# A change to a kernel

A Trainium2 kernel in raw Bass. Each change is traced through the code before it is run; then its result is given, and at the end why.

## The inputs

From the reference program:

~~~python
D_MODEL = 1024
BATCH = 1
SEQ = 512
DEPTH = 1
N_BRANCH = 4
BR_WIDTH = 512
CONV_K = 4
NORM_EPS = 1e-6
GDN_HEADS = 4
GDN_DK = 128
GDN_DV = 128
GDN_CHUNK = 64
GLA_HEADS = 4
GLA_DK = 64
GLA_DV = 128
GLA_LOWRANK = 16
GLA_GATE_NORMALIZER = 16.0
GLA_CHUNK = 64
SSD_HEADS = 8
SSD_HEADDIM = 64
SSD_STATE = 128
SSD_GROUPS = 2
SSD_CHUNK = 64
NSA_HEADS = 8
NSA_KV_HEADS = 2
NSA_HEADDIM = 64
CMP_BLOCK = 32
CMP_STRIDE = 16
SEL_BLOCK = 64
SEL_TOPK = 16
WINDOW = 512
NSA_QBLOCK = 64
FORCED_SCORE = 1e4
GDN_QK = GDN_HEADS * GDN_DK
GDN_V = GDN_HEADS * GDN_DV
GLA_K = GLA_HEADS * GLA_DK
GLA_V = GLA_HEADS * GLA_DV
SSD_INNER = SSD_HEADS * SSD_HEADDIM
SSD_BC = SSD_GROUPS * SSD_STATE
NSA_Q = NSA_HEADS * NSA_HEADDIM
NSA_KV = NSA_KV_HEADS * NSA_HEADDIM
D_IN = sum(w for _, w in IN_SPLITS)
F32 = jnp.float32
_first_inputs = first_inputs
_narrow_inputs = first_inputs
N_MEM = 256
ATTN_HEADS = 8
ATTN_HEAD_DIM = D_MODEL // 16
RET_HEADS = 4
RET_QK_DIM = D_MODEL // 16
def setup_inputs(seed=0):
    out = dict(first_inputs(seed))
    for name, value in second_inputs(seed + 1).items():
        if name != "x":
            out[name + "_2"] = value
    return out
def setup_inputs(seed=0):
    import zlib
    import numpy as np
    out = dict(_drawn_inputs(seed))
    spreads = {}
    factors = {'mem_2': 6.192,
     'norm_mix_w_2': 8.0,
     'attn_q_norm_w_2': 8.0,
     'attn_k_norm_w_2': 8.0,
     'ret_decay_f_2': 47.648,
     'ret_decay_b_2': 47.968,
     'ret_gn_w_2': 8.0,
     'norm_mem_w_2': 8.0,
     'norm_memkv_w_2': 8.0,
     'w_mq_2': 7.453,
     'w_mkv_2': 5.737,
     'mem_q_norm_w_2': 8.0,
     'mem_k_norm_w_2': 8.0,
     'w_mo_2': 5.932,
     'norm_moe_w_2': 8.0,
     'w_group_2': 3.023,
     'w_router_2': 2.929,
     'w_exp_gate_2': 2.768}
    for name, (base, spread) in spreads.items():
        noise = np.random.default_rng([zlib.crc32(name.encode()), seed]).standard_normal(out[name].shape)
        drawn = base * np.exp(spread * noise) if base else spread * noise
        out[name] = jnp.asarray(drawn.astype(out[name].dtype))
    for name, factor in factors.items():
        out[name] = (out[name] * factor).astype(out[name].dtype)
    return out
~~~

## The kernel

This version passes the check below. Parts that the changes do not touch are left out, as marked.

~~~python
import itertools
import math
from contextlib import ExitStack
import numpy as np
import concourse.bass as bass
from concourse import mybir
F32 = mybir.dt.float32
F32R = mybir.dt.float32r
I32 = mybir.dt.int32
U32 = mybir.dt.uint32
ALU = mybir.AluOpType
ACT = mybir.ActivationFunctionType
AX = mybir.AxisListType
P = 128
# ... lines 15 to 17 left out
NT = SEQ // P
# ... lines 19 to 37 left out
N_EXPERTS = 32
N_GROUPS = 4
FF = 512
SLOTS = 64
# ... lines 42 to 108 left out
    def up(self, by=1):
        self.n += by
        return self.sem, by
    def at(self, k):
        return self.sem, self.base + k
    def now(self):
        return self.sem, self.n
class Core:
# ... lines 117 to 140 left out
    def sb(self, stack, name, shape, dt=F32):
        self.uid += 1
        return stack.enter_context(self.nc.sbuf_tensor(f"{name}_{self.uid}", shape, dt))
    def ps(self, stack, name, shape=(P, SEQ), dt=F32):
        self.uid += 1
        return stack.enter_context(self.nc.psum_tensor(f"{name}_{self.uid}", list(shape), dt))
# ... lines 147 to 159 left out
def sum_of(nc, out, pairs):
    for n, (lhsT, rhs) in enumerate(pairs):
        last = nc.tensor.matmul(out, lhsT, rhs, start=(n == 0), stop=(n == len(pairs) - 1))
    return last
# ... lines 164 to 168 left out
def placed(core, name, offset, shape, dt=F32):
    core.uid += 1
    return core.nc.alloc_sbuf_tensor_at(f"{name}_{core.uid}", shape, dt, offset=core.work + offset)
class Dense:
    SLOTS, HIGHS, WIDTH = 3, 2, 3072
    def __init__(self, core, stack, units):
        self.core, self.units = core, units
        self.at = {name: n for n, (name, _) in enumerate(units)}
        self.ring = core.sb(stack, "unit_ring", [P, self.SLOTS, self.WIDTH])
        self.low = core.nc.alloc_sbuf_tensor_at("unit_low", [P, self.SLOTS, self.WIDTH], F32R,
                                                offset=core.nc.sbuf_base - self.SLOTS * self.WIDTH * 4)
        self.high = core.sb(stack, "unit_high", [P, self.HIGHS, self.WIDTH], F32R)
        self.tails = [core.nc.sbuf_base - (self.HIGHS - i) * self.WIDTH * 4 + 8 * KB for i in range(-self.SLOTS, self.HIGHS)]
        self.bank = [core.ps(stack, f"dense{b}") for b in range(2)]
# ... lines 183 to 188 left out
    def tail(self, i, name, shape, offset=0):
# ... lines 190 to 209 left out
        _, k, c = self.units[n][1][part]
# ... lines 211 to 227 left out
        now, self.pieces_left = self.pieces_left[:count], self.pieces_left[count:]
# ... lines 229 to 253 left out
    def fill(self, emit, after=None):
# ... lines 255 to 264 left out
    def channels(self, n, part, col, src, kd=KD, ntok=SEQ, after=None, chunks=None):
# ... lines 266 to 281 left out
    def channels_by_half(self, n, part, col, src, kd=KD, after=None, chunks=None):
# ... lines 283 to 369 left out
        _, token, b = bank_fill
        @self.core.section.vector
        def _(dve):
            dve.wait_ge(*token)
            read(dve, self.bank[b]).then_inc(*self.core.vfree.up())
# ... lines 375 to 377 left out
        _, token, b = bank_fill
        @self.core.section.scalar
        def _(act):
            act.wait_ge(*token)
            read(act, self.bank[b]).then_inc(*self.core.afree.up())
# ... lines 383 to 412 left out
        _, token, b = got
# ... lines 414 to 455 left out
def dense_z(core, ring, S, name, z, temps, halves=False):
# ... lines 457 to 514 left out
def dense_merge(core, ring, S, n, merged, temps, halves=False):
    nc = core.nc
    gated, added = core.sig("gate_tanh"), core.sig("branch_added")
    for i in range(4):
        unit = ring.at[f"merge{n}_{i}"]
        for c in range(2):
# ... lines 521 to 524 left out
            t, part = temps[:, gb], temps[:, 2 + gb]
# ... lines 526 to 545 left out
            if n:
                product, before = core.vfree.now(), S.pool_chunk.get(chunk)
                @core.section.gpsimd
                def _(pool):
# ... lines 550 to 552 left out
                    nc.gpsimd.tensor_tensor(merged[:, chunk, :], merged[:, chunk, :], part, ALU.add).then_inc(*added.up())
# ... lines 554 to 579 left out
def last_merge(core, ring, S, merged, held, temps):
# ... lines 581 to 586 left out
        _, token, b = ring.channels(unit, 0, chunk % 2 * P, S.hT)
        ring.round(3)
        at = b if chunk < 6 else None
        t, before = (temps[:, b], S.temp_free[b]) if chunk < 6 else (held[:, chunk - 4, :], held_free[chunk - 4])
# ... lines 591 to 601 left out
    def product(chunk):
        i = max(0, chunk // 2 - 1)
        unit = ring.at[f"merge3_branch{i}"]
        last = chunk in (3, 5, 7)
        _, token, b = ring.channels(unit, 0, (chunk if chunk < 4 else chunk % 2) * P, S.yT, kd=4, after=S.yT_ready)
# ... lines 607 to 609 left out
        part, part_free = temps[:, 2 + b], S.temp_free[2 + b]
        @core.section.vector
        def _(dve):
# ... lines 613 to 616 left out
            nc.vector.scalar_tensor_tensor(out=part, in0=t, scalar=1.0, in1=ring.bank[b][:], op0=ALU.add, op1=ALU.mult).then_inc(*core.vfree.up())
# ... lines 618 to 620 left out
        before = S.pool_chunk[chunk]
        @core.section.gpsimd
        def _(pool):
            pool.wait_ge(*taken)
            pool.wait_ge(*before)
            nc.gpsimd.tensor_tensor(merged[:, chunk, :], merged[:, chunk, :], part, ALU.add).then_inc(*added.up())
# ... lines 627 to 647 left out
def gdn_core(core, S, dec, y, qT, kT, vT, k, v, attnT, place, scratch):
    nc, ins, c = core.nc, core.ins, S.banks
    H, B = 4, 64
# ... lines 651 to 657 stand in the diff
    flat = [(qT[:, h, :], ("gdn_q%d" % (h // 2), h % 2)) for h in range(H)] + [(kT[:, h, :], ("gdn_k%d" % (h // 2), h % 2)) for h in range(H)]
    squared, summed = [], []
    def sum_squares(g):
        @section.tensor
        def _(pe):
            pe.wait_ge(*squared[g])
            S.take(pe, g % 2)
            nc.tensor.matmul(c[g % 2][:], core.ones, sq[:, g % 2, :], start=True, stop=True).then_inc(*products.up())
# ... lines 666 to 726 left out
            def _(act):
                act.wait_ge(*turned)
                nc.scalar.copy(dst, src).then_inc(*scalars.up())
# ... lines 730 to 732 left out
            def _(dve):
                dve.wait_ge(*turned)
                nc.vector.tensor_copy(dst, src).then_inc(*vectors.up())
# ... lines 736 to 749 left out
    def _(sp):
        at, _ = core.const_at["level0"]
        masks = ins["shape_constants"][:, at:at + 6 * P].rearrange("p (l n) -> p l n", n=P)
        for s in halves:
            sp.dma_start(level[s], masks[s, :, s]).then_inc(*core.dma.up(16))
            sp.dma_start(one_b[s], core.const("ident")[s, s]).then_inc(*core.dma.up(16))
    levels_landed = core.dma.now()
    scored, decayed = {}, {}
    def scores(t):
        rows, kk, qk = c[t % 2], c[2 + t % 2], c[4 + t % 2]
        tile = slice(t * P, (t + 1) * P)
        @section.tensor
        def _(pe):
            S.take(pe, t % 2, 2 + t % 2, 4 + t % 2)
            if t == 0:
# ... lines 765 to 771 stand in the diff
                last = nc.tensor.matmul(qk[:, h * P:(h + 1) * P], kT[:, h, tile], qT[:, h, tile], start=True, stop=True)
            last.then_inc(*products.up())
        got = products.now()
        dl, da, dq = (decays[t % 2][:, i, :] for i in range(3))
        before = decayed.get(t - 2)
        @section.vector
        def _(dve):
# ... lines 779 to 785 left out
            r, l, a = four(rows[:]), four(dl), four(da)
            link(nc.vector.tensor_tensor(l, strict[:].unsqueeze(1).to_broadcast([P, H, P]), r, ALU.subtract))
            link(nc.vector.tensor_tensor(a, causal[:].unsqueeze(1).to_broadcast([P, H, P]), r, ALU.add))
            link(nc.vector.tensor_tensor(l, l, hb(cum, t), ALU.add))
            nc.vector.tensor_tensor(a, a, hb(cum, t), ALU.subtract).then_inc(*vectors.up())
        spread = vectors.now()
        @section.scalar
        def _(act):
# ... lines 794 to 798 left out
            nc.scalar.activation(dq, rows[:], ACT.Exp).then_inc(*scalars.up())
# ... lines 800 to 802 left out
        def _(pool):
            q, l = qT[:, :, tile], four(dl)
            pool.wait_ge(*exped)
            nc.gpsimd.tensor_tensor(l, l, hb(beta, t), ALU.mult).then_inc(*pools.up())
# ... lines 807 to 810 left out
        dl, da, _ = (decays[t % 2][:, i, :] for i in range(3))
# ... lines 812 to 893 left out
    def update(j):
        lvl, t = jobs[j]
        @section.vector
        def _(dve):
            if lvl == 0:
# ... lines 899 to 902 left out
                nc.vector.tensor_tensor(invT_b[:, t], ones, first[j % 2], ALU.subtract).then_inc(*vectors.up())
# ... lines 904 to 906 left out
            if lvl < LEVELS - 1:
                nc.vector.tensor_tensor(invT_b[:, t], invT_b[:, t], second[j % 2], ALU.subtract)
                nc.vector.tensor_tensor(inv_b[:, t], inv_b[:, t], third[j % 2], ALU.subtract).then_inc(*vectors.up())
# ... lines 910 to 913 left out
            nc.vector.tensor_tensor(inv_b[s, t], inv_b[s, t], third[j % 2][s], ALU.subtract).then_inc(*vectors.up())
# ... lines 915 to 941 left out
        def _(dve):
            dve.wait_ge(*twice[j])
            nc.vector.memset(four(invT[:, t, :])[halves[1], :, halves[0]], 0.0)
            nc.vector.tensor_scalar(four(invT[:, t, :])[0:B, :, B:P], second[j % 2][0:B], -1.0, None, ALU.mult).then_inc(*vectors.up())
# ... lines 946 to 1006 left out
        def _(act):
            act.wait_ge(*solved[t])
            nc.scalar.copy(u[:, t, :], c[t % 2][:])
            nc.scalar.copy(wT[:, t, :], c[2 + t % 2][:]).then_inc(*scalars.up())
# ... lines 1011 to 1015 left out
    def _(dve):
        nc.vector.memset(state[:], 0.0).then_inc(*vectors.up())
# ... lines 1018 to 1029 left out
        read = products.now()
        @section.vector
        def _(dve):
            dve.wait_ge(*read)
            nc.vector.tensor_tensor(new[:, t % 2, :], u[:, t, :], c[4][:], ALU.subtract).then_inc(*vectors.up())
# ... lines 1035 to 1058 left out
        def _(act):
            act.wait_ge(*stepped)
            nc.scalar.copy(y[:, t, :], c[t % 2][:]).then_inc(*scalars.up())
# ... lines 1062 to 1068 left out
    before = S.reduced.get(t - 2)
    @core.section.scalar
    def _(act):
        act.wait_ge(*S.y_tile[t])
        if before:
            act.wait_ge(*before)
        nc.scalar.activation(sq, y[:, t, :], ACT.Square).then_inc(*scalars.up())
    squared = scalars.now()
    @core.section.vector
    def _(dve):
        dve.wait_ge(*squared)
        nc.vector.tensor_reduce(S.head_sums[:, t * 4:(t + 1) * 4], sq.rearrange("p (h w) -> p h w", h=4), AX.X, ALU.add
                                ).then_inc(*vectors.up())
    S.reduced[t] = vectors.now()
def finish_branch(core, S, y, z, place, gain, heads, eps, banks, ahead=False):
    nc, c = core.nc, S.banks
    section = core.section
# ... lines 1086 to 1115 left out
    def _(act):
        act.wait_ge(*summed)
        f = 1.0 if heads == 1 else 4.0
        nc.scalar.activation(sums, sums, ACT.Sqrt, scale=f / width, bias=eps[:, 0:1]).then_inc(*scalars.up())
    rooted = scalars.now()
    @section.vector
    def _(dve):
        dve.wait_ge(*rooted)
        nc.vector.reciprocal(sums, sums).then_inc(*vectors.up())
# ... lines 1125 to 1174 left out
        def _(dve):
            dve.wait_ge(*high)
            nc.vector.tensor_tensor(yT[:, 1, :, tile], src, yT[:, 0, :, tile], ALU.subtract).then_inc(*vectors.up())
# ... lines 1178 to 1185 left out
    section = core.section
# ... lines 1187 to 1198 left out
        def _(dve):
            dve.wait_ge(*got)
            nc.vector.tensor_tensor(gk[:, t, :], c[b][:, 0:256], b_gk[:], ALU.add).then_inc(*vectors.up())
# ... lines 1202 to 1205 left out
    def _(act):
        link = linker(act, core.achain)
        act.wait_ge(*added)
        link(nc.scalar.activation(mag[:], gk[:], ACT.Abs))
        nc.scalar.activation(mag[:], mag[:], ACT.Exp, scale=-1.0).then_inc(*scalars.up())
# ... lines 1211 to 1213 left out
    def _(act):
        act.wait_ge(*exped)
        nc.scalar.activation(mag[:], mag[:], ACT.Ln, bias=core.one[:, 0:1]).then_inc(*scalars.up())
    logged = scalars.now()
    @section.vector
    def _(dve):
        link = linker(dve, core.vchain)
        dve.wait_ge(*logged)
        link(nc.vector.scalar_tensor_tensor(out=gk[:], in0=gk[:], scalar=0.0, in1=mag[:], op0=ALU.min, op1=ALU.subtract))
        nc.vector.tensor_scalar(gk[:], gk[:], 1.0 / 16.0, None, ALU.mult).then_inc(*vectors.up())
    S.gk_ready = vectors.now()
    yield
def gla_core(core, S, y, qk, v, gk, place):
    nc, c = core.nc, S.banks
    H, DK, DV = 4, 64, 128
    section = core.section
# ... lines 1230 to 1235 left out
    dec = place("state_decay", 92 * KB + 3584 + 2048, [DK, NT * H])
# ... lines 1237 to 1241 left out
    def _(sp):
        for token in S.core_done:
            sp.wait_ge(*token)
        for i, name in enumerate(names):
            sp.dma_start(mats[:, i, :], core.const(name)).then_inc(*core.dma.up(16))
    landed = core.dma.now()
    @section.vector
    def _(dve):
        for token in S.core_done:
            dve.wait_ge(*token)
        nc.vector.memset(state[:], 0.0).then_inc(*vectors.up())
# ... lines 1253 to 1264 left out
    def _(act):
        for token in S.core_done:
            act.wait_ge(*token)
        act.wait_ge(*summed)
        nc.scalar.activation(dec[:], c[0][0:DK, 0:NT * H], ACT.Exp).then_inc(*scalars.up())
# ... lines 1270 to 1318 left out
                def _(act):
                    act.wait_ge(*got)
                    nc.scalar.copy(facT[:, n, :], c[b][0:DK, :]).then_inc(*scalars.up())
# ... lines 1322 to 1324 left out
                def _(dve):
                    dve.wait_ge(*got)
                    nc.vector.tensor_copy(facT[:, n, :], c[b][0:DK, :]).then_inc(*vectors.up())
# ... lines 1328 to 1392 left out
def ssd_core(core, S, dec, skip, y, x, Bt, bT, cT, place):
    nc, c = core.nc, S.banks
    H, HD = 8, 64
    section = core.section
    products, vectors, scalars = (core.sig(f"core_{n}") for n in ("products", "vectors", "scalars"))
    pools = core.sig("core_pools")
    decay = [place("decay", (72 + 4 * i) * KB, [P, H, P]) for i in range(2)]
    xdt = [place("x_dt", (80 + 2 * i) * KB, [P, SEQ]) for i in range(2)]
# ... lines 1401 to 1407 stand in the diff
    @section.vector
    def _(dve):
        for token in before:
            dve.wait_ge(*token)
        nc.vector.memset(state[:], 0.0).then_inc(*vectors.up())
    moved = vectors.now()
    stepped, weighed, ended = {}, {}, {}
    def scores(t):
        tile = slice(t * P, (t + 1) * P)
        @section.tensor
        def _(pe):
            S.take(pe, 0, 1, 2)
# ... lines 1420 to 1427 stand in the diff
        got = products.now()
        d = decay[t % 2]
        @section.vector
        def _(dve):
# ... lines 1432 to 1435 left out
            for half in range(2):
                link(nc.vector.tensor_tensor(d[:, 4 * half:4 * half + 4, :], c[half][:].rearrange("p (h c) -> p h c", h=4),
                                             causal[:].unsqueeze(1).to_broadcast([P, 4, P]), ALU.add))
            nc.vector.tensor_tensor(d[:], d[:], hb(cum, t, P), ALU.subtract).then_inc(*vectors.up())
        spread = S.bank_free[0] = S.bank_free[1] = vectors.now()
        @section.scalar
        def _(act):
            act.wait_ge(*spread)
            nc.scalar.activation(d[:], d[:], ACT.Exp).then_inc(*scalars.up())
        exped = scalars.now()
        @section.gpsimd
        def _(pool):
# ... lines 1448 to 1455 left out
            nc.gpsimd.tensor_tensor(per(xend[t % 2][:]), per(xdt[t % 2][:]), hb(e_rest, t, HD), ALU.mult).then_inc(*pools.up())
# ... lines 1457 to 1465 left out
    def outputs(t, moved):
# ... lines 1467 to 1492 left out
        def _(dve):
# ... lines 1494 to 1504 left out
            nc.vector.tensor_tensor(y[:, t, :], y[:, t, :], part[:], ALU.add).then_inc(*vectors.up())
# ... lines 1506 to 1518 left out
def dense_gla(core, ring, S, qk, v, names, halves=False):
# ... lines 1520 to 1538 left out
    nc, bank = core.nc, S.banks[5]
# ... lines 1540 to 1549 left out
    def _(act):
        act.wait_ge(*turned)
        nc.scalar.copy(dst, bank[:].rearrange("p (t n) -> p t n", t=NT)).then_inc(*scalars.up())
    S.bank_free[5] = scalars.now()
    return turned, scalars.now()
def dense_ssd_x(core, ring, S, x, xT, taps, bias, temps):
    def turn(chunk):
        name, c = f"ssd_x{chunk // 2}", chunk % 2
        S.conv_out_free[("ssd_x1", "ssd_b")[chunk // 2], c], S.ssd_x_ready = turn_chunk(
            core, S, xT[:, c, :], S.chunk[name, c], x[:, :, chunk * P:(chunk + 1) * P])
    chunk = 0
    for i in range(2):
        for _ in dense_conv(core, ring, S, f"ssd_x{i}", taps, bias, 2 * i, lambda c: xT[:, c, :], temps, False):
# ... lines 1563 to 1567 left out
def dense_ssd_bc(core, ring, S, Bt, bT, cT, taps, bias, temps):
    def turn(g):
        _, S.ssd_ready = turn_chunk(core, S, bT[:, g, :], S.chunk["ssd_b", g], Bt[:, :, g * P:(g + 1) * P])
    for c, _ in enumerate(dense_conv(core, ring, S, "ssd_b", taps, bias, 4, lambda c: bT[:, c, :], temps, False)):
# ... lines 1572 to 1575 left out
    for _ in dense_conv(core, ring, S, "ssd_c", taps, bias, 6, lambda c: cT[:, c, :], temps, False):
# ... lines 1577 to 1632 left out
    section = core.section
# ... lines 1634 to 1658 left out
    def _(act):
        act.wait_ge(*got)
        nc.scalar.copy(pb[:], c[0][0:HD, 0:2]).then_inc(*scalars.up())
# ... lines 1662 to 1693 left out
    def _(dve):
        dve.wait_ge(*got)
        nc.vector.tensor_copy(kcmpT[:, 0:N_CMP], c[2][:, 0:N_CMP])
        nc.vector.tensor_copy(vcmp[0:N_CMP], c[3][0:N_CMP, 0:P].rearrange("p (g d) -> p g d", g=2)).then_inc(*vectors.up())
    S.bank_free[2] = S.bank_free[3] = S.compressed = vectors.now()
    yield
def nsa_attention(core, S, z, gates, qT, ksT, kwT, vs, vw, kcmpT, vcmp, place):
    nc, c = core.nc, S.banks
    HD = 64
    section = core.section
# ... lines 1704 to 1802 left out
    def turn(j, pe):
# ... lines 1804 to 1816 left out
    def keep(j, act):
        for f, heads in enumerate(fills[j], first_fill[j]):
# ... lines 1819 to 1821 left out
            cols, rows = len(heads) * chunks[j] * P, min(P, jobs[j]["n"])
            nc.scalar.copy(prT[0:rows, f % 4, 0:cols], t_bank[f % 2][0:rows, 0:cols]).then_inc(*turned.up())
            keep_token[f] = turned.now()
    def mix(j, pe):
# ... lines 1826 to 1834 left out
        for k in range(count):
            for i, half in enumerate(halves):
                f, at = place_of(j, i)
                rows, v = jobs[j]["v"][i][k]
# ... lines 1839 to 1851 left out
    for j in range(n + 3):
        if j < n and j % 12 == 0 and 2 <= j // 12 + 1 < 4 and j:
            tables(j // 12 + 1)
        @section.tensor
# ... lines 1856 to 1865 stand in the diff
                if j < n:
                    maximum(j, i, dve)
            if 1 <= j < n + 1:
# ... lines 1869 to 1872 left out
        def _(act):
            if j < n:
                exponentials(j, act)
            if 2 <= j < n + 2:
                keep(j - 2, act)
# ... lines 1878 to 1885 left out
def sparse_channels(core, S, y):
    nc, section = core.nc, core.section
    vectors, scalars = core.sig("core_vectors"), core.sig("core_scalars")
    for h in range(4):
        @section.scalar
        def _(act):
            act.wait_ge(*S.gated[h])
            act.wait_ge(*S.yT_free)
            nc.scalar.copy(S.yT[:, 0, h, :], y[:, h, :]).then_inc(*scalars.up())
        high = scalars.now()
        @section.vector
        def _(dve):
            dve.wait_ge(*high)
            nc.vector.tensor_tensor(S.yT[:, 1, h, :], y[:, h, :], S.yT[:, 0, h, :], ALU.subtract).then_inc(*vectors.up())
    S.yT_ready = vectors.now()
def small_chain(core, ring, S, w_small, w_pair, smallT, small, gkT, head_par, dec, temp):
    nc, c = core.nc, S.banks
    section = core.section
    products, vectors, scalars = (core.sig(f"core_{n}") for n in ("products", "vectors", "scalars"))
    rate, dt, cum, e_cum, e_rest, e_total, beta, gates = (dec[n] for n in ("rate", "dt", "cum", "e_cum", "e_rest", "e_total", "beta", "gates"))
    @section.scalar
    def _(act):
        act.wait_ge(*S.small_landed)
        nc.scalar.copy(w_pair[:, 0], w_small[:]).then_inc(*scalars.up())
    rounded = scalars.now()
    @section.vector
    def _(dve):
        dve.wait_ge(*rounded)
        nc.vector.tensor_tensor(w_pair[:, 1], w_small[:], w_pair[:, 0], ALU.subtract).then_inc(*vectors.up())
# ... lines 1915 to 1958 left out
    def _(act):
        act.wait_ge(*exped)
        nc.scalar.activation(e[:], e[:], ACT.Ln, bias=core.one[:, 0:1]).then_inc(*scalars.up())
    logged = scalars.now()
    @section.vector
    def _(dve):
        link = linker(dve, core.vchain)
        dve.wait_ge(*logged)
        nc.vector.tensor_scalar(beta[:], beta[:], 0.5, 0.5, ALU.mult, ALU.add)
        nc.vector.tensor_scalar(gates[:], gates[:], 0.5, 0.5, ALU.mult, ALU.add)
        link(nc.vector.scalar_tensor_tensor(out=dt[:], in0=x[:], scalar=0.0, in1=e[:], op0=ALU.max, op1=ALU.add))
# ... lines 1970 to 1975 stand in the diff
    @section.tensor
    def _(pe):
        S.take(pe, 4)
        pe.wait_ge(*rated)
        nc.tensor.matmul(c[4][:, 0:n], core.upto, flat(rate), start=True, stop=True)
        nc.tensor.matmul(c[4][:, n:2 * n], core.ones, flat(rate), start=True, stop=True).then_inc(*products.up())
    summed = products.now()
    @section.vector
    def _(dve):
# ... lines 1985 to 1995 stand in the diff
    S.bank_free[4] = S.decays_ready = scalars.now()
    yield
def first_norm(core, ring, S, x, gain, hT, place):
    nc = core.nc
    section = core.section
# ... lines 2001 to 2007 left out
        def _(act):
            act.wait_ge(*S.x_landed[t])
            nc.scalar.activation(junk[t][:], x[:, t, :], ACT.Square, accum_out=rs[:, t:t + 1]).then_inc(*scalars.up())
# ... lines 2011 to 2013 left out
        def _(dve):
            dve.wait_ge(*S.x_landed[t])
            nc.vector.tensor_tensor_reduce(junk[t][:], x[:, t, :], x[:, t, :], 1.0, 0.0, ALU.mult, ALU.add, rs[:, t:t + 1]
                                           ).then_inc(*vectors.up())
# ... lines 2018 to 2028 left out
        def _(dve):
            dve.wait_ge(*rooted[t])
            nc.vector.reciprocal(rs[:, t:t + 1], rs[:, t:t + 1]).then_inc(*vectors.up())
# ... lines 2032 to 2034 left out
        def _(dve):
            dve.wait_ge(*inverted[t])
            nc.vector.tensor_scalar(x[:, t, :], x[:, t, :], rs[:, t:t + 1], None, ALU.mult).then_inc(*vectors.up())
# ... lines 2038 to 2040 left out
        def _(act):
            act.wait_ge(*inverted[t])
            nc.scalar.mul(x[:, t, :], x[:, t, :], rs[:, t:t + 1]).then_inc(*scalars.up())
        scaled[t] = scalars.now()
    @section.scalar
    def _(act):
        nc.scalar.preload_act_table_set(SQRT)
# ... lines 2048 to 2076 left out
    def keep_chunk(k):
# ... lines 2078 to 2085 left out
        def _(dve):
            dve.wait_ge(*high)
            nc.vector.scalar_tensor_tensor(out=hT[:, 1, k, :], in0=banks[k][:], scalar=gain[:, k:k + 1], in1=hT[:, 0, k, :],
                                           op0=ALU.mult, op1=ALU.subtract).then_inc(*vectors.up())
# ... lines 2090 to 2098 left out
def split_merged(core, S, merged, k):
    nc, section, hT = core.nc, core.section, S.hT
    vectors, scalars = core.sig("core_vectors"), core.sig("core_scalars")
    @section.scalar
    def _(act):
        if k == 0:
            act.wait_ge(*S.last_gate)
        act.wait_ge(*S.merged_chunk[k])
        nc.scalar.mul(hT[:, 0, k, :], merged[:, k, :], 0.5).then_inc(*scalars.up())
    high = scalars.now()
    @section.vector
    def _(dve):
        dve.wait_ge(*high)
        nc.vector.scalar_tensor_tensor(out=hT[:, 1, k, :], in0=merged[:, k, :], scalar=0.5, in1=hT[:, 0, k, :],
                                       op0=ALU.mult, op1=ALU.subtract).then_inc(*vectors.up())
    S.split[k] = vectors.now()
def output_projection(core, ring, S, x, xin, gain_row, w_high, w_low, temps, turn_memory, mem_keys, load_mix_gain):
    nc = core.nc
    section = core.section
# ... lines 2118 to 2122 left out
    part = S.out_part
# ... lines 2124 to 2126 left out
    def _(sp):
        sp.wait_ge(*split[KD - 1])
        for t in range(NT):
            sp.dma_start(x[:, t, :], xin[:, t, :]).then_inc(*S.x_sems[t].up(16))
# ... lines 2131 to 2152 left out
    def residual(t):
# ... lines 2154 to 2164 left out
        def _(dve):
            dve.wait_ge(*squared)
            nc.vector.tensor_tensor(sums[:, 0:1], sums[:, 0:1], sums[:, 1:2], ALU.add).then_inc(*vectors.up())
        summed = vectors.now()
        @section.scalar
        def _(act):
            act.wait_ge(*summed)
            nc.scalar.activation(sums[:, 0:1], sums[:, 0:1], ACT.Sqrt, scale=1.0 / D, bias=core.eps[:, 0:1]).then_inc(*scalars.up())
# ... lines 2173 to 2192 left out
        def _(dve):
            dve.wait_ge(*again[t])
            nc.vector.tensor_tensor(x[:, t, :], x[:, t, :], part[:], ALU.add).then_inc(*vectors.up())
# ... lines 2196 to 2199 left out
    def turn(t):
        turned[t] = turn_rows(core, S, S.normed_rows[:, t % 2, :], ready[t], hT, slice(t * P, (t + 1) * P), (2 * (t % 2), 2 * (t % 2) + 1),
                              [done[t, 1]])
# ... lines 2203 to 2214 left out
    turn(2)
    next(mem_keys)
    turn(3)
# ... lines 2218 to 2220 left out
def blocks(core, x, xin, route, route_landed):
    nc, ins = core.nc, core.ins
# ... lines 2223 to 2230 stand in the diff
    S.causal = core.sb(st, "causal", [P, P])
    head_gain = {n: core.sb(st, n, [P, w]) for n, w in (("onorm_b", P), ("onorm_c", SEQ))}
    assert nc.sbuf_base >= core.route_end
    S.head_sums = core.sb(st, "head_sums", [P, 22])
    S.hT = hT = core.sb(st, "hT", [P, 2, KD, SEQ], F32R)
    ring = Dense(core, st, dense_units(ins) + dense_units_two(ins))
    S.banks = [core.ps(st, f"core{b}") for b in range(6)]
    temps = core.sb(st, "dense_temps", [P, 4, SEQ])
    core.sb(st, "block_one_work", [P, WORK // 4])
    core.work = nc.sbuf_base - WORK
    experts = ExpertRing(core, nc.sbuf_base)
    place = lambda name, offset, shape, dt=F32: placed(core, name, offset, shape, dt)
    def scratch(name, offset, shape):
        core.uid += 1
        return nc.alloc_sbuf_tensor_at(f"{name}_{core.uid}", shape, F32, offset=core.x_at + offset)
# ... lines 2246 to 2259 left out
        core.section = section
# ... lines 2261 to 2263 left out
            def _(sp):
                for dst, src in pairs:
                    sp.dma_start(dst, src).then_inc(*landed.up(16))
# ... lines 2267 to 2276 left out
        def _(sp):
            for t in range(NT):
                sp.dma_start(x[:, t, :], xin[:, t, :]).then_inc(*S.x_sems[t].up(16))
# ... lines 2280 to 2303 left out
        def _(dve):
            dve.wait_ge(*S.sums_landed)
# ... lines 2306 to 2369 left out
        for i, _ in enumerate(finish):
# ... lines 2371 to 2374 left out
        for i, _ in enumerate(linear):
# ... lines 2376 to 2393 left out
        for i, _ in enumerate(finish):
# ... lines 2395 to 2415 left out
        for i, _ in enumerate(finish):
# ... lines 2417 to 2437 left out
        def _(sp):
            for i in range(4):
                sp.dma_start(w_raw[:, 2 * i:2 * i + 2, :], w_out[:, 2 * i:2 * i + 2, :]).then_inc(*S.x_sems[i].up(16))
# ... lines 2441 to 2459 left out
            def _(act):
                act.wait_ge(*w_landed[k // 2])
                nc.scalar.copy(w_high(k)[:, cols], w_raw[:, k, cols]).then_inc(*ring.rounded.up())
# ... lines 2463 to 2465 left out
                def _(dve):
                    dve.wait_ge(*rounded)
                    nc.vector.tensor_tensor(w_low[:, k, cols], w_raw[:, k, cols], w_high(k)[:, cols], ALU.subtract).then_inc(*rest_by_vector.up())
# ... lines 2469 to 2471 left out
                def _(pool):
                    pool.wait_ge(*rounded)
                    nc.gpsimd.tensor_tensor(w_low[:, k, cols], w_raw[:, k, cols], w_high(k)[:, cols], ALU.subtract).then_inc(*ring.split.up())
# ... lines 2475 to 2503 left out
    def _(eng):
        for token in tokens:
            eng.wait_ge(*token)
def run(steps):
    for _ in steps:
        pass
def weave(steps, fills, counts):
    for i, _ in enumerate(steps):
        for _ in range(counts[i] if i < len(counts) else 0):
# ... lines 2513 to 2527 left out
    section = core.section
# ... lines 2529 to 2548 left out
def turn_rows(core, S, rows, ready, dst, tile, banks, dst_free=()):
    nc, c = core.nc, S.banks
    section = core.section
# ... lines 2552 to 2572 left out
        def _(dve):
            dve.wait_ge(*high)
            nc.vector.tensor_tensor(dst[:, 1, ks, tile], src, dst[:, 0, ks, tile], ALU.subtract).then_inc(*vectors.up())
# ... lines 2576 to 2583 left out
    bank, turned, b = ring.fill(emit, after=ready)
# ... lines 2585 to 2587 left out
    section = core.section
# ... lines 2589 to 2591 left out
    def _(act):
        act.wait_ge(*ready)
        act.wait_ge(*free)
        nc.scalar.copy(dst[:, 0, k, :], bank[:]).then_inc(*high_done.up())
    high = high_done.now()
    @section.vector
    def _(dve):
        dve.wait_ge(*high)
        nc.vector.tensor_tensor(dst[:, 1, k, :], bank[:], dst[:, 0, k, :], ALU.subtract).then_inc(*low_done.up())
# ... lines 2601 to 2636 left out
def dense_channels(core, ring, S, name, units, out, scale=None, src=None, chunks=None, between=None):
# ... lines 2638 to 2667 left out
class TurnedRows:
# ... lines 2669 to 2671 left out
    def __getitem__(self, at):
        _, part, k, cols = at
        return self.low[k][:, cols] if part else self.high[:, k, cols]
def turn_unit(core, S, x, rows, gain, gain_landed, i, done):
    nc, section = core.nc, core.section
# ... lines 2677 to 2708 left out
    nc, section = core.nc, core.section
# ... lines 2710 to 2722 left out
    def _(dve):
        dve.wait_ge(*summed)
        nc.vector.tensor_scalar(terms[:], sums[:], EPS / D, EPS * EPS, ALU.mult, ALU.add).then_inc(*vectors.up())
# ... lines 2726 to 2743 left out
    section = core.section
# ... lines 2745 to 2749 left out
        def _(pe):
            pe.wait_ge(*squared[g])
            S.take(pe, g % 2)
            sum_of(nc, c[g % 2][:, 0:width], [(ones, sq[g % 2][:, i, 0:width]) for i in range(len(groups[g]))]).then_inc(*products.up())
        summed.append(products.now())
        @section.scalar
        def _(act):
            act.wait_ge(*summed[g])
            nc.scalar.copy(inv[:, g, 0:width], c[g % 2][:, 0:width]).then_inc(*scalars.up())
# ... lines 2759 to 2800 left out
    section = core.section
# ... lines 2802 to 2812 left out
    def _(dve):
        link = linker(dve, core.vchain)
        dve.wait_ge(*logged)
        link(nc.vector.scalar_tensor_tensor(out=lg[:], in0=lg[:], scalar=0.0, in1=mag[:], op0=ALU.min, op1=ALU.subtract))
# ... lines 2817 to 2826 left out
        def _(act):
            act.wait_ge(*spread)
            nc.scalar.activation(decays[h][:], decays[h][:], ACT.Exp).then_inc(*scalars.up())
# ... lines 2830 to 2833 left out
    section = core.section
# ... lines 2835 to 2937 left out
    section = core.section
# ... lines 2939 to 2972 left out
def mixer_attention(core, S, qT, kT, v, tables, sc, pr, prT, neg, sums, inv):
    nc, c = core.nc, S.banks
    HD = 64
    section = core.section
# ... lines 2977 to 3035 left out
    def turn(j, pe):
# ... lines 3037 to 3075 left out
    for j in range(n + 4):
        if j < n and j % 4 == 0 and 1 <= j // 4 < 3:
            fetch(j // 4 + 1)
        @section.tensor
# ... lines 3080 to 3089 stand in the diff
                if j < n:
                    maximum(j, i, dve)
            if 1 <= j < n + 1:
# ... lines 3093 to 3110 left out
    section = core.section
# ... lines 3112 to 3154 left out
def memory_attention(core, S, qT, kT, roots, pr, prT, neg, sums, inv, top):
    nc, c = core.nc, S.banks
    section = core.section
# ... lines 3158 to 3161 left out
    def scores(j, pe):
# ... lines 3163 to 3168 left out
        sum_of(nc, c[j % 2][:, 0:N_MEM], [(qT[:, 2 * h + i, t * P:(t + 1) * P], kT[:, 2 * h + i, :]) for i in range(2)]).then_inc(*scored.up())
# ... lines 3170 to 3195 left out
    def turn(j, pe):
# ... lines 3197 to 3239 left out
        bank, mixed, b = ring.fill(emit, after=S.mem_turned_in[h])
        ring.free[b] = split_chunk(core, S, bank, mixed, S.hT, 2 * h + i)
    S.mem_mixed[h] = mixed
def block_two(core, ring, S, x, place, load, temps, mem_keys, memT, kT_mem, route, route_landed, experts):
    nc, ins, section = core.nc, core.ins, core.section
# ... lines 3245 to 3290 left out
    for _ in range(5):
# ... lines 3292 to 3305 left out
    for i, _ in enumerate(attention):
# ... lines 3307 to 3325 left out
    def _(sp):
        load_route_weights(core, route, route_landed, sp)
    rows = TurnedRows(place)
    turn = lambda i, done: turn_unit(core, S, x, rows, mem_gain, gain_landed, i, done)
# ... lines 3330 to 3343 left out
    def _(act):
        nc.scalar.preload_act_table_set(LOG_AND_EXP)
    def attend(count):
        for _ in range(count):
            next(jobs)
    for _ in range(4):
# ... lines 3350 to 3376 left out
    def _(sp):
        for n, token in enumerate((values_done, values_done, S.mem_scored, S.mem_scored, S.mem_jobs_turned)):
            sp.wait_ge(*token)
            experts.load(sp, n)
    memory_output(core, ring, S, x, [S.chunk["turned", k] for k in range(KD)], route, route_landed, experts.x_parts)
    experts.logits = S.banks[0]
def memory_output(core, ring, S, x, chunks, route, route_landed, x_parts):
    nc, c, section, tail = core.nc, S.banks, core.section, ring.tail
# ... lines 3385 to 3399 left out
    def turn(i, f):
# ... lines 3401 to 3481 left out
    def _(act):
        act.wait_ge(*summed_of[2])
        nc.scalar.copy(partial[0:36, :], sums_bank[0:36, :]).then_inc(*kept.up())
# ... lines 3485 to 3502 left out
def expert_layout():
# ... lines 3504 to 3519 left out
    upto = [{e: reader[:n + 1].count(e) for e in "av"} for n in range(len(order))]
# ... lines 3521 to 3528 left out
ROUTE_CONSTANTS = ("group_slots", "below", "expert_first", "expert_halves", "group_ids", "minus_row")
class ExpertRing:
    SLOTS = 7
    ORDER = (0, 3, 1, 4, 6, 7, 8)
    def __init__(self, core, end):
        self.core = core
# ... lines 3535 to 3545 left out
    def item(self, n):
        p, i = n // 6, n % 6
        kind = ("gate", "up", "gate", "up", "down", "down")[i]
        part = i % 2 if kind == "down" else i // 2
        width = D if kind == "down" else FF
        rows = 2 * P if kind == "down" else 4 * P
# ... lines 3552 to 3560 left out
    def load_half(self, sp, n, half):
# ... lines 3562 to 3564 left out
        rows = slice(half * k, (half + 1) * k)
# ... lines 3566 to 3568 left out
def moe(core, x, gain, part_gain, route, route_landed, experts):
    nc, ins = core.nc, core.ins
    st = ExitStack()
    sb = lambda n, s, dt=F32: core.sb(st, n, s, dt)
    E, S = N_EXPERTS, SLOTS
    PAIRS, GROUPS, RING = E // 2, E // 8, experts.SLOTS
    ITEMS = 6 * PAIRS
    order, place, reader, upto = expert_layout()
# ... lines 3577 to 3599 left out
    cnt, more, over = sb("cnt", [E, 1]), sb("more", [E, 8]), sb("over", [E, 1])
# ... lines 3601 to 3623 left out
    def wait_read(eng, job):
        n = place[job]
        eng.wait_ge(*(side_a if reader[n] == "a" else side_v).at(upto[n][reader[n]]))
# ... lines 3627 to 3647 left out
    def rank_tokens(pe):
# ... lines 3649 to 3655 left out
        nc.tensor.matmul(side[2][:, 3 * E:NT * E], ones_r, both_r[:, 0:E], start=False, stop=True).then_inc(*ranked.up())
# ... lines 3657 to 3687 left out
    def expand(pe, p, i, halves=(0, 1)):
        n, g, q, part = 6 * p + i, p // 4, p % 4, i // 2
        bank = up_bank if i % 2 else gate_bank
        view, _ = item(n)
        for half in halves:
            if i % 2 == 0:
                wait_read(pe, ("gather", g, 4 * part + 2 * half + 1))
# ... lines 3695 to 3720 left out
        view, _ = item(n)
# ... lines 3722 to 3727 left out
    def scatter(pe, p, i):
# ... lines 3729 to 3734 left out
        rows = pickT[:, p % 2, t * P:(t + 1) * P]
        cols = slice(h * SEQ, (h + 1) * SEQ)
        nc.tensor.matmul(side_bank(job)[:], rows, y_hi[:, cols], start=True, stop=False)
        nc.tensor.matmul(side_bank(job)[:], rows, y_lo[:, cols], start=False, stop=True).then_inc(*filled.up())
    def account_sums(pe, step):
        job = ("account", step, 0)
        pe_wait_side(pe, job)
        bank = side_bank(job)
        if step == 1:
            last = sum_of(nc, bank[0:E, 0:1], [(picked2[:, c, t * E:(t + 1) * E], core.ones[:, 0:1]) for c in range(2) for t in range(NT)])
# ... lines 3745 to 3751 stand in the diff
            last = nc.tensor.matmul(bank[0:1, N_OVER:N_OVER + 1], core.ones[0:E, 0:1], over[:], start=True, stop=True)
        last.then_inc(*filled.up())
# ... lines 3754 to 3782 left out
    def choose_experts(dve, link):
# ... lines 3784 to 3809 left out
        nc.vector.tensor_reduce(rs[:], route["sums"][:].rearrange("p (t i) -> p t i", t=NT), AX.X, ALU.add).then_inc(*totalled.up())
# ... lines 3811 to 3847 left out
    def gate_tokens(dve, link):
# ... lines 3849 to 3853 left out
        nc.vector.tensor_tensor(gates[:], gates[:], rs[:].unsqueeze(1).to_broadcast([P, 2, NT]), ALU.mult).then_inc(*gates_s.up())
# ... lines 3855 to 3875 left out
    def rest_of_rows(dve, p, h):
# ... lines 3877 to 3880 left out
        nc.vector.tensor_tensor(y_lo[:, cols], row_bank[h][:], y_hi[:, cols], ALU.subtract).then_inc(*split.up())
# ... lines 3882 to 3888 left out
    def account(dve, link, step):
        job = ("account", step, 0)
        bank = side_bank(job)
        wait_filled(dve, job)
        if step == 1:
            nc.vector.tensor_scalar(cnt[:], bank[0:E, 0:1], float(S - CAP), None, ALU.add).then_inc(*side_v.up())
            wait_read(dve, job)
            link(nc.vector.tensor_scalar(more[:], group_slots[0:E, 1:9], float(S), cnt[:, 0:1], ALU.mult, ALU.is_lt))
            nc.vector.tensor_reduce(over[:], more[:], AX.X, ALU.add).then_inc(*counted.up())
        elif step == 2:
            link(nc.vector.tensor_copy(incl[:], bank[0:E, E:E + 1]))
            nc.vector.tensor_scalar(ended[:], group_slots[0:E, 0:N_OVER], incl[:, 0:1], None, ALU.is_ge).then_inc(*based.up())
            nc.vector.tensor_scalar(later[:], bank[:, 0:E], float(S), float(S * E - CAP), ALU.mult, ALU.add).then_inc(*side_v.up())
# ... lines 3902 to 3940 left out
    def spill_products(pe, o):
# ... lines 3942 to 3958 left out
        for kind, bank, done in (("gate", gate_bank, s_gate), ("up", up_bank, s_up)):
# ... lines 3960 to 3978 left out
        for i in range(2 * NT):
# ... lines 3980 to 3982 left out
            rows = pickT[:, 0, t * P:(t + 1) * P]
# ... lines 3984 to 4027 left out
    with core.block() as block:
# ... lines 4029 to 4103 left out
        def _(act):
            act.wait_ge(*route_landed.now())
            nc.scalar.copy(ones_r, core.ones).then_inc(*constants_r.up())
            nc.scalar.copy(below_r, route["below"][:]).then_inc(*constants_r.up())
            nc.scalar.copy(halves_r, route["expert_halves"][:]).then_inc(*constants_r.up())
# ... lines 4109 to 4192 left out
    st.close()
def build_program(nc, ins, out):
    core = Core(nc, ins, out)
    core.const_at = CONST_AT
    top = ExitStack()
# ... lines 4198 to 4203 stand in the diff
    x = core.sb(top, "x", [P, NT, D])
    core.x_at = nc.sbuf_base - NT * D * 4
    start = at = nc.sbuf_base
    def late(name, shape):
        nonlocal at
        out = nc.alloc_sbuf_tensor_at(name, shape, F32, offset=at)
        at += -(-4 * math.prod(shape[1:]) // 32) * 32
        return out
    route = {n: late(f"route_{n}", [P, CONST_AT[n][1]]) for n in ROUTE_CONSTANTS}
    route["w"], gains = late("w_route", [P, KD, 36]), late("moe_gains", [P, 2, KD])
    route["gains"], route["sums"] = gains, late("route_sums", [P, 4 * NT])
    core.route_end = at
    route_landed = core.sig("route_weights_landed")
    experts = blocks(core, x, ins["x"][0].rearrange("(t p) d -> p t d", p=P), route, route_landed)
    core.sb(top, "route_space", [P, (at - start) // 4])
    moe(core, x, gains[:, 0, :], gains[:, 1, :], route, route_landed, experts)
CONST_AT, CONSTANTS = shape_constants()
# ... lines 4221 to 4258 left out
~~~

## The check

Each version is built for the chip and then run in the instruction-level simulator with its race detector on. The run must end, and the outputs must be finite and agree with the reference within bounds. A version can fail by a data race, a semaphore race, a deadlock, NaN or inf, wrong values, a read of memory that it has not written, or a refusal by the build. The simulator fills memory that was never written with NaN and refuses most reads of bytes that still belong to an earlier tile.

## Change 1, to the kernel above

~~~diff
--- before.py
+++ after.py
@@ -651,7 +651,7 @@
     halves = (slice(0, B), slice(B, P))
     section = core.section
     products, vectors, scalars, pools = (core.sig(f"core_{n}") for n in ("products", "vectors", "scalars", "pools"))
-    cum, e_cum, e_rest, e_total, rate, beta = (dec[n] for n in ("cum", "e_cum", "e_rest", "e_total", "rate", "beta"))
+    cum, e_cum, e_rest, e_total, beta = (dec[n] for n in ("cum", "e_cum", "e_rest", "e_total", "beta"))
     four = lambda ap: ap.rearrange("p (h c) -> p h c", h=H)
     hb = lambda ap, t: ap[:, t, 0:H].unsqueeze(2).to_broadcast([P, H, P])
     sq, inv = place("squares", 0, [P, 2, SEQ]), scratch("norms", 0, [P, 8, SEQ])
@@ -765,7 +765,8 @@
                 pe.wait_ge(*normed[-1])
                 pe.wait_ge(*S.decays_ready)
             for h in range(H):
-                nc.tensor.matmul(rows[:, h * P:(h + 1) * P], rate[:, t, h:h + 1].to_broadcast([P, P]), core.upto, start=True, stop=True)
+                sum_of(nc, rows[:, h * P:(h + 1) * P], [(dec[part][:, t, h:h + 1].to_broadcast([P, P]), core.upto_rounded[:])
+                                                        for part in ("rate_high", "rate_low")])
             for h in range(H):
                 nc.tensor.matmul(kk[:, h * P:(h + 1) * P], kT[:, h, tile], kT[:, h, tile], start=True, stop=True)
             for h in range(H):
@@ -1401,7 +1402,7 @@
     xend = [place("x_end", (84 + 2 * i) * KB, [P, SEQ]) for i in range(2)]
     state, part = place("state", 92 * KB, [P, SEQ]), place("part", 94 * KB, [P, SEQ])
     causal = S.causal
-    cum, e_cum, e_rest, e_total, rate, dt = (dec[k] for k in ("cum", "e_cum", "e_rest", "e_total", "rate", "dt"))
+    cum, e_cum, e_rest, e_total, dt = (dec[k] for k in ("cum", "e_cum", "e_rest", "e_total", "dt"))
     hb = lambda ap, t, w: ap[:, t, 4:12].unsqueeze(2).to_broadcast([P, H, w])
     per = lambda ap: ap.rearrange("p (h c) -> p h c", h=H)
     before = S.core_done
@@ -1420,8 +1421,8 @@
             if t == 0:
                 pe.wait_ge(*S.ssd_ready)
             for h in range(H):
-                nc.tensor.matmul(c[h // 4][:, (h % 4) * P:(h % 4 + 1) * P], rate[:, t, 4 + h:5 + h].to_broadcast([P, P]), core.upto,
-                                 start=True, stop=True)
+                sum_of(nc, c[h // 4][:, (h % 4) * P:(h % 4 + 1) * P], [(dec[part][:, t, 4 + h:5 + h].to_broadcast([P, P]), core.upto_rounded[:])
+                                                                       for part in ("rate_high", "rate_low")])
             for g in range(2):
                 last = nc.tensor.matmul(c[2][:, g * P:(g + 1) * P], bT[:, g, tile], cT[:, g, tile], start=True, stop=True)
             last.then_inc(*products.up())
@@ -1856,10 +1857,10 @@
         def _(pe):
             if j < n:
                 scores(j, pe)
+            if 2 <= j < n + 2:
+                turn(j - 2, pe)
             if 3 <= j < n + 3:
                 mix(j - 3, pe)
-            if 2 <= j < n + 2:
-                turn(j - 2, pe)
         @section.vector
         def _(dve):
             for i in range(2):
@@ -1970,6 +1971,11 @@
         link(nc.vector.tensor_tensor(rate[:], dt[:], a[:].unsqueeze(1).to_broadcast([P, NT, 12]), ALU.mult))
         nc.vector.tensor_scalar(rate[:], rate[:], -1.0, None, ALU.mult).then_inc(*vectors.up())
     rated = vectors.now()
+    @section.scalar
+    def _(act):
+        act.wait_ge(*rated)
+        nc.scalar.copy(dec["rate_high"][:], rate[:]).then_inc(*scalars.up())
+    rate_rounded = scalars.now()
     yield
     n = NT * 12
     flat = lambda ap: ap[:].rearrange("p t h -> p (t h)")
@@ -1985,11 +1991,14 @@
         link = linker(dve, core.vchain)
         dve.wait_ge(*summed)
         link(nc.vector.tensor_copy(flat(cum), c[4][:, 0:n]))
+        dve.wait_ge(*rate_rounded)
+        nc.vector.tensor_tensor(dec["rate_low"][:], rate[:], dec["rate_high"][:], ALU.subtract)
         nc.vector.tensor_tensor(flat(e_rest), c[4][:, n:2 * n], flat(cum), ALU.subtract).then_inc(*vectors.up())
     spread = vectors.now()
     @section.scalar
     def _(act):
         act.wait_ge(*spread)
+        nc.scalar.copy(core.upto_rounded[:], core.upto)
         nc.scalar.activation(e_rest[:], e_rest[:], ACT.Exp)
         nc.scalar.activation(e_cum[:], cum[:], ACT.Exp)
         nc.scalar.activation(flat(e_total), c[4][:, n:2 * n], ACT.Exp).then_inc(*scalars.up())
@@ -2223,8 +2232,11 @@
     st = ExitStack()
     S = Progress()
     w_in = ins["w_in"][0].rearrange("(k p) n -> p k n", p=P)
+    rate_at = nc.sbuf_base
     dec = {n: core.sb(st, n, [P, NT, w]) for n, w in (("rate", 12), ("dt", 12), ("cum", 12), ("e_cum", 12),
                                                       ("e_rest", 12), ("e_total", 12), ("beta", 4), ("gates", 24))}
+    dec["rate_high"] = core.sb(st, "rate_high", [P, NT, 12], F32R)
+    dec["rate_low"] = nc.alloc_sbuf_tensor_at("rate_low", [P, NT, 12], F32R, offset=rate_at)
     small_of = {n: core.sb(st, n, s) for n, s in (
         ("conv_a", [P, 12, 4]), ("conv_c", [P, 8, 4]), ("conv_bias_c", [P, 8]), ("d_skip_c", [P, 8]))}
     head_par = core.sb(st, "head_parameters", [P, 24])
@@ -3080,10 +3092,10 @@
         def _(pe):
             if j < n:
                 scores(j, pe)
+            if 3 <= j < n + 3:
+                turn(j - 3, pe)
             if 4 <= j < n + 4:
                 mix(j - 4, pe)
-            if 3 <= j < n + 3:
-                turn(j - 3, pe)
         @section.vector
         def _(dve):
             for i in range(2):
@@ -3745,7 +3757,7 @@
         elif step == 2:
             pe.wait_ge(*counted.at(1))
             nc.tensor.matmul(bank[:, 0:E], over[:, 0:1].to_broadcast([E, P]), route["below"][0:E, 0:E], start=True, stop=True)
-            last = nc.tensor.matmul(bank[0:E, E:E + 1], core.upto[0:E, 0:E], over[:], start=True, stop=True)
+            last = sum_of(nc, bank[0:E, E:E + 1], [(route["below"][0:E, 0:E], over[:]), (core.ident[0:E, 0:E], over[:])])
         else:
             pe.wait_ge(*based.at(1))
             nc.tensor.matmul(bank[0:1, 0:N_OVER], core.ones[0:E, 0:1], ended[:], start=True, stop=True)
@@ -4198,6 +4210,7 @@
     ident = core.sb(top, "ident", [P, P])
     ones = core.sb(top, "ones", [P, P])
     upto_m = core.sb(top, "upto", [P, P])
+    core.upto_rounded = nc.alloc_sbuf_tensor_at("upto_rounded", [P, P], F32R, offset=nc.sbuf_base - 4 * P)
     few = core.sb(top, "few", [P, 4])
     core.ident, core.ones, core.upto, core.eps, core.eps4, core.gn_eps, core.one = (
         ident[:], ones[:], upto_m[:]) + tuple(few[:, i:i + 1] for i in range(4))
~~~

### Trace

1. The diff, in order.
 - `gdn_core` and `ssd_core` drop `rate` from their unpacking.
 - Their row matmuls become `sum_of` over `rate_high` and `rate_low` against `core.upto_rounded`, in banks c[0] and c[1].
 - `nsa_attention` and another attention loop at line 3080 move `turn` ahead of `mix` on the tensor queue.
 - `small_chain` gains a scalar copy into `rate_high`, a vector subtract into `rate_low`, and a scalar copy into `upto_rounded`.
 - `blocks` allocates `rate_high` (192 bytes per partition) and lays `rate_low` at `rate_at`.
 - `account_sums` step 2 replaces `core.upto` by `below` plus `ident`.
 - `build_program` lays `upto_rounded` over `upto_m`.

2. Are the aliases on the intended bytes? `rate_at = nc.sbuf_base` is read just before the dictionary, whose first entry is `rate`: 4·12·4 = 192 bytes. The preceding allocation is `x`, 16384 bytes, and `x_at` is itself found by subtracting from `sbuf_base`. `few` is 16 bytes; `late` advances its addresses in units of 32, which suggests padding there. `rate_low` has the same shape and size, so it covers `rate` exactly. `upto_rounded` sits at `sbuf_base - 512` directly after `upto_m`, which is 128·4 = 512 bytes. Both match.

3. Does growth hurt placement? The addition is 192 bytes. `assert nc.sbuf_base >= core.route_end` only becomes easier to meet. WORK and other terms are left out, so no total can be formed.

4. `rate_high`: DVE writes `rate`, with `.then_inc(*vectors.up())` giving `rated`. ACT does `act.wait_ge(*rated)` and copies, producing `rate_rounded`. DVE waits `rate_rounded` before the subtraction. Since the ACT copy is the only new reader of `rate`, the overwrite follows it.

5. `rate_low` overwrites `rate`. Who else reads `rate`? The two matmuls into c[4] read `flat(rate)`, and the last increments `products`. DVE has `dve.wait_ge(*summed)` ahead of the subtraction. Matmuls complete in program order on TensorE, as the Trainium skill states, so both reads are over. The subtraction is elementwise with output on the same bytes as in0, same dtype width, so each element is read before it is replaced. The two later printed readers of `rate`, in the GDN and SSD cores, are removed by this diff.

6. Is `rate_low` published? It carries no increment; the next DVE instruction, writing `e_rest`, carries `spread`. VectorE's queue is strict FIFO, and the skill's drain description has the next operation held until the pipe empties. ACT waits `spread`, and its last activation gives `decays_ready`. GDN waits `S.decays_ready` at t == 0 on the tensor queue. The subtraction's neighbour writes `e_rest` and reads `cum`, sharing nothing with it; `cum` itself is covered by `link`.

7. `upto_rounded` is an in-place ACT copy. Could PE still be reading `core.upto`? The printed reader is `nc.tensor.matmul(c[4][:, 0:n], core.upto, flat(rate), ...)`, issued before the matmul that signals `summed`; `summed` leads to `spread`, which ACT awaits. The upto DMA precedes that matmul too. Its entries select a running sum, 0 or 1, so rounding changes nothing for any fp32 reader afterwards. The copy precedes three activations on the FIFO scalar queue, and the last signals `decays_ready`.

8. SSD has no wait on `decays_ready` in the printed lines; it waits `S.ssd_ready`. Its order relative to GDN is in left-out lines of `blocks`. The earlier version read `rate` and `cum` under the same arrangement, and `decays_ready` is older than the new data only if the copy came after it. It does not: the new writes precede that increment, so any order that puts the tensor queue behind `decays_ready` covers these.

9. Legality of the new matmuls: both operands are F32R, each written by ACT or DVE into an F32R tensor. The output is 128 fp32 columns. For h = 0..3 the GDN groups sit at columns 0, 128, 256 and 384 of one 2 KiB bank. Each group is start, then accumulate, and closes before the next start. A later start clears bits over the bank, yet the closed groups' data stay. For SSD h = 0..7, `h // 4` splits these over c[0] and c[1]. High plus low retains far more than one rounded product, so values hold.

10. `account_sums` step 2: the old result was the inclusive sum over k ≤ m. With `below` as rhs, the first matmul gives a per-expert base; `later` uses it as slots before an expert, so `below[k, m]` stands for k < m. As lhsT it gives k < m, and `ident` adds k = m. The pair accumulates in column E after its own start; columns 0..E-1 are closed. Same sum, exact small integers.

11. The NSA reorder. Could `turn(j-2)` now wait on something that needs `mix(j-3)`? The printed `keep` writes `prT[..., f % 4, ...]` from `t_bank[f % 2]`. A fill's columns are `len(heads) * chunks * P`, and the halves loop has two places, so one job uses at most two fills. Take a middle job with fills f and f+1. Turning them needs t_bank back from f-2 and f-1, belonging to job j-3 and kept by ACT in trip j-1. Those keeps need prT slots last used by f-6 and f-5, job j-5, mixed in trip j-2. No edge returns to `mix(j-3)`.

12. Edges: trip 2 has `turn(0)` and no mix; trip 3 runs `turn(1)` then `mix(0)`, whose `keep(0)` was emitted in trip 2. Last trip n+2 runs only `mix(n-1)` on the tensor queue. `keep(j-2)` in trip j reuses slots f-4, job j-4, mixed in trip j-1. So ACT cannot wait on a later mix either. The bodies' waits are partly left out.

13. The line-3080 loop makes the same swap with one extra trip of lag: `turn(j-3)` before `mix(j-4)`. Its buffer lines are left out; the printed lines show no dependence of turn on the preceding mix.

14. Weighing: no certain fault emerges. The riskiest access is the in-place F32R rewrite of `rate`, closed by `dve.wait_ge(*summed)` together with `dve.wait_ge(*rate_rounded)`. Remaining doubt lies in unseen waits of `turn`, where a deadlock would be the likeliest failure. The forecast is that the version passes.

Verdict before the run: it passes the check (chance of passing: 82 in 100).

### Result

The version passed the check. It also gave the right result on a Trainium2 chip.

## Why change 1 passed

A near version read memory that it had not written, or went out of bounds:

~~~text
RuntimeError: Attempt to read data for sbuf tensor upto_3 (id: 8) accessed memory that's potentially conflicting with
  - upto_rounded_49 (line 4213, 
~~~

From that version to this one:

~~~diff
--- before.py
+++ after.py
@@ -3758,5 +3758,5 @@
             pe.wait_ge(*counted.at(1))
             nc.tensor.matmul(bank[:, 0:E], over[:, 0:1].to_broadcast([E, P]), route["below"][0:E, 0:E], start=True, stop=True)
-            last = nc.tensor.matmul(bank[0:E, E:E + 1], core.upto[0:E, 0:E], over[:], start=True, stop=True)
+            last = sum_of(nc, bank[0:E, E:E + 1], [(route["below"][0:E, 0:E], over[:]), (core.ident[0:E, 0:E], over[:])])
         else:
             pe.wait_ge(*based.at(1))
~~~

The riskiest spot is the overlay `core.upto_rounded = nc.alloc_sbuf_tensor_at("upto_rounded", [P, P], F32R, offset=nc.sbuf_base - 4 * P)`, which takes exactly the 512 bytes per partition of `upto_m`. Once `nc.scalar.copy(core.upto_rounded[:], core.upto)` has written them, the simulator refuses a read under the name `upto`.

That copy waits for `spread`. The vector engine raises it after `dve.wait_ge(*summed)`, so the matmul `nc.tensor.matmul(c[4][:, 0:n], core.upto, flat(rate), start=True, stop=True)` has finished. Later printed readers no longer use the old name: both cores' row products take `core.upto_rounded[:]`, and `account_sums` takes `route["below"]` plus `core.ident`.

The near version differs only in that last place. It still read `core.upto[0:E, 0:E]` during `moe`, long after the copy. The message names `upto_3` as the tensor read and `upto_rounded_49` as the conflicting one, which fits that line. The replacement gives the same inclusive sum: `below` supplies the earlier experts and the identity the expert itself.

The deciding rule is the check's ownership of bytes, shown by the message. The values there are likely unchanged by rounding, so harm on a chip from the near version is unlikely; not run.

`rate_low` over `rate` is safe likewise: both core readers of `rate` were removed.

The trace in hindsight. The forecast rested mainly on the orderings in steps 4, 5 and 7, which hold, but the `account_sums` hunk's purpose was missed.

Step 7 is right about the values but wrongly clears later readers where it says rounding "changes nothing for any fp32 reader afterwards": a reader named `core.upto` is refused, as the near run shows. Step 10 argues only that the sums agree and does not see that the old name had to go.

Step 4 miscounts where it calls the ACT copy the only new reader of `rate`: the subtraction reads it too, though as the overwriting instruction itself, which step 5 covers.

Step 6 overstates the drain, "the next operation held until the pipe empties": the Trainium skill adds that a next op that is not held starts earlier.

Step 8 rests on left-out lines of `blocks`, steps 11 to 13 on left-out bodies of `turn` and `mix`, and step 10 on the unseen contents of `below`. The pass settles deadlock there, and the values, for this run.

To carry over. When a new tensor is laid over an old one, list every later read under the old name across the whole kernel, distant phases included, even if the overwrite leaves the values equal; check too that the overwrite waits for the earlier readers.
